# A change to a kernel

A Trainium2 kernel in Tile. Each change is traced through the code before it is run; then its result is given, and at the end why.

## The inputs

From the reference program:

~~~python
D_MODEL = 1024
BATCH = 1
SEQ = 512
DEPTH = 1
DEC_BATCH = 1
DEC_SEQ = 512
PAST_LEN = 128
MIX_WIDTH = D_MODEL
RET_WIDTH = MIX_WIDTH // 2
SSM_WIDTH = MIX_WIDTH - RET_WIDTH
RET_HEADS = 4
RET_HEAD_DIM = RET_WIDTH // RET_HEADS
RET_CHUNK = 128
ROPE_BASE = 10000.0
SSM_GROUP = 16
SSM_GROUPS = SSM_WIDTH // SSM_GROUP
SSM_STATE = 64
DT_MIN = 1e-3
DT_MAX = 1e-1
D_FF = 2816
CONV_WIDTH = 3
EPS = 1e-6
IN_WIDTH = 4 * RET_WIDTH + SSM_WIDTH
kernel_name = "hybrid_retention_s5_encoder"
_drawn_inputs = setup_inputs
def setup_inputs(seed: int = 0) -> dict:
    key = jax.random.key(seed)
    ks = jax.random.split(key, 24)
    f32 = jnp.float32
    nrm = lambda k, s, sc: jax.random.normal(k, s, f32) * sc
    n_idx = jnp.arange(SSM_STATE, dtype=f32)
    sdir = (DEPTH, 2, SSM_GROUPS)
    return {
        "x_prompt": jax.random.normal(ks[0], (BATCH, SEQ, D_MODEL), f32),
        "x_sample": jax.random.normal(ks[1], (DEC_BATCH, DEC_SEQ, D_MODEL), f32),
        "norm_mix": 1.0 + nrm(ks[2], (DEPTH, D_MODEL), 0.02),
        "w_in": nrm(ks[3], (DEPTH, D_MODEL, IN_WIDTH), D_MODEL ** -0.5),
        "ret_gn_gain": 1.0 + nrm(ks[4], (DEPTH, RET_WIDTH), 0.02),
        "s5_lambda_re": -0.5 + nrm(ks[5], sdir + (SSM_STATE,), 0.01),
        "s5_lambda_im": math.pi * n_idx + nrm(ks[6], sdir + (SSM_STATE,), 0.01),
        "s5_log_dt": jax.random.uniform(ks[7], sdir, f32, math.log(DT_MIN), math.log(DT_MAX)),
        "s5_B_re": nrm(ks[8], sdir + (SSM_STATE, SSM_GROUP), (2 * SSM_GROUP) ** -0.5),
        "s5_B_im": nrm(ks[9], sdir + (SSM_STATE, SSM_GROUP), (2 * SSM_GROUP) ** -0.5),
        "s5_C_re": nrm(ks[10], sdir + (SSM_GROUP, SSM_STATE), SSM_STATE ** -0.5),
        "s5_C_im": nrm(ks[11], sdir + (SSM_GROUP, SSM_STATE), SSM_STATE ** -0.5),
        "s5_D": nrm(ks[12], (DEPTH, SSM_WIDTH), 1.0),
        "s5_glu_w": nrm(ks[13], (DEPTH, SSM_WIDTH, SSM_WIDTH), SSM_WIDTH ** -0.5),
        "s5_glu_b": nrm(ks[14], (DEPTH, SSM_WIDTH), 0.01),
        "w_out": nrm(ks[15], (DEPTH, MIX_WIDTH, D_MODEL), MIX_WIDTH ** -0.5),
        "norm_ffn": 1.0 + nrm(ks[16], (DEPTH, D_MODEL), 0.02),
        "w_up": nrm(ks[17], (DEPTH, D_MODEL, 2 * D_FF), D_MODEL ** -0.5),
        "conv_w": nrm(ks[18], (DEPTH, CONV_WIDTH, 2 * D_FF), CONV_WIDTH ** -0.5),
        "conv_b": nrm(ks[19], (DEPTH, 2 * D_FF), 0.01),
        "w_down": nrm(ks[20], (DEPTH, D_FF, D_MODEL), D_FF ** -0.5),
        "norm_final": 1.0 + nrm(ks[21], (D_MODEL,), 0.02),
    }
def setup_inputs(seed=0):
    import zlib
    import numpy as np
    out = dict(_drawn_inputs(seed))
    spreads = {}
    factors = {'norm_mix': 2.988,
     'ret_gn_gain': 6.801,
     's5_lambda_re': 200.0,
     's5_C_im': 110.152,
     's5_glu_b': 189.086,
     'norm_ffn': 10.848,
     'conv_b': 21.665,
     'norm_final': 20.689,
     's5_lambda_im': 39.32,
     's5_log_dt': 40.664,
     's5_B_re': 55.352,
     's5_B_im': 52.728,
     's5_C_re': 64.0}
    for name, (base, spread) in spreads.items():
        noise = np.random.default_rng([zlib.crc32(name.encode()), seed]).standard_normal(out[name].shape)
        drawn = base * np.exp(spread * noise) if base else spread * noise
        out[name] = __import__('jax').numpy.asarray(drawn.astype(out[name].dtype))
    for name, factor in factors.items():
        out[name] = (out[name] * factor).astype(out[name].dtype)
    return out
~~~

## The kernel

This version passes the check below. Parts that the changes do not touch are left out, as marked.

~~~python
import math
from contextlib import ExitStack
import numpy as np
import concourse.bass as bass
import concourse.tile as tile
from concourse import mybir
from concourse._compat import with_exitstack
F32 = mybir.dt.float32
F32R = mybir.dt.float32r
I32 = mybir.dt.int32
AF = mybir.ActivationFunctionType
ALU = mybir.AluOpType
PSUM = bass.MemoryType.PSUM
DRAM = bass.MemoryType.DRAM
P = 128
NK = 8
NT = 1024
NH = 4
NG = 32
NF = 22
# ... lines 21 to 35 left out
def trunk_kernel(ctx: ExitStack, tc: tile.TileContext, xT, w_in, w_out, w_up, w_dn, w_glu, vec, s5p, s5d, cst, gain, outT):
    nc = tc.nc
    V, A, G, T = nc.vector, nc.scalar, nc.gpsimd, nc.tensor
    cp = ctx.enter_context(tc.tile_pool(name="cp", bufs=1))
    wp = ctx.enter_context(tc.tile_pool(name="wp", bufs=2))
# ... lines 41 to 44 left out
    def slot(dt, name):
        return gp.tile([P, NT], dt, tag="g", name=name)
    def bank(tag, name):
        return pp.tile([P, 512], F32, tag="pb", name=name, bufs=8)
    def mm(out, lhsT, rhs, start, stop):
        T.matmul(out, lhsT, rhs, start=start, stop=stop, skip_group_check=True)
    def mm3(out, aH, aL, bH, bL, start, stop):
        mm(out, aH, bH, start, False)
        mm(out, aH, bL, False, False)
        mm(out, aL, bH, False, stop)
    def tt(out, a, b, op, eng=None):
        (eng or V).tensor_tensor(out=out, in0=a, in1=b, op=op)
    def ts(out, a, s1, op0, s2=None, op1=None):
# ... lines 58 to 61 left out
    def stt(out, a, s, b, op0, op1):
        V.scalar_tensor_tensor(out=out, in0=a, scalar=s, in1=b, op0=op0, op1=op1)
    def act(out, a, func=AF.Copy, **kw):
        A.activation(out=out, in_=a, func=func, **kw)
    def hs(h, n=P):
        return slice(h * n, (h + 1) * n)
    def wsplit(raw, name, low=None, alloc=None):
        wH = alloc(F32R, f"{name}_H") if alloc else wp.tile([P, NT], F32R, tag="wH", name=f"{name}_H")
        wL = alloc(F32R, f"{name}_L") if alloc else wp.tile([P, NT], F32R, tag="wL", name=f"{name}_L")
        act(wH, raw)
        tt(wL, raw, wH[:, :].bitcast(F32), ALU.subtract, low or G)
        return wH, wL
    def wload(src, name):
        raw = wp.tile([P, NT], F32, tag="raw", name=f"{name}_r")
        nc.sync.dma_start(out=raw, in_=src)
        return raw
    def wchunk(src, name, low=None, alloc=None):
        return wsplit(wload(src, name), name, low, alloc)
    def rsqrt(dst, src, scale, tmp=None, v=None, t=None):
# ... lines 81 to 85 left out
        for _ in range(3):
# ... lines 87 to 91 left out
    ones = cp.tile([P, P], F32, name="ones")
# ... lines 93 to 96 left out
    gmix, gffn, gfin = vecs[:, 0:8], vecs[:, 8:16], vecs[:, 16:24]
    glub = vecs[:, 24:28]
    cw = vecs[:, 28:28 + 132].rearrange("p (j f) -> p j f", j=3)
    cb = vecs[:, 160:204]
# ... lines 101 to 109 left out
    s1 = s5.enter_context(tc.tile_pool(name="s1", bufs=1))
    early = ExitStack()
    pq = early.enter_context(tc.tile_pool(name="pq", bufs=1))
# ... lines 113 to 115 left out
    def load_x(kf):
        raw = pq.tile([P, NT], F32, tag="xraw", name=f"x{kf}_r", bufs=4)
        nc.sync.dma_start(out=raw, in_=xT[kf])
        xraw[kf] = raw
    def split_x(kf):
        raw = xraw[kf]
        h, lo_ = slot(F32R, f"x{kf}_H"), slot(F32R, f"x{kf}_L")
        act(h, raw, scale=gmix[:, kf:kf + 1])
# ... lines 124 to 126 left out
    def square_x(kf):
        raw = xraw.pop(kf)
        if kf == 0:
            act(sqs, raw, AF.Square)
        else:
            sq = pq.tile([P, NT], F32, tag="sq", name=f"sq{kf}", bufs=2)
# ... lines 133 to 143 left out
        elif (j, part) not in wi:
            wi[j, part] = wchunk(w_in[2 * j + part], f"wi{j}_{part}", V if j == 0 else None)
    def project(j, kind, evac, hook=None, mid=None):
        banks = []
        for kf in range(NK):
# ... lines 149 to 155 left out
            wH, wL = wi[j, kf // 4]
# ... lines 157 to 174 left out
    def evac_u(hh):
        def f(i, ps):
            if i == 0:
                u_all.extend(slot(F32, f"u_all{2 * hh + n}") for n in range(2))
            if i % 2 or hh == 0:
                for n in range(2):
                    act(u_all[2 * hh + n][:, :].rearrange("p (g i c) -> p g i c", g=8, i=8)[:, :, 7 - i, :],
                        ps[:, hs(n)].rearrange("p (g c) -> p g c", g=8), scale=rr[:, i:i + 1])
            else:
                for n in range(2):
                    ts(u_all[2 * hh + n][:, :].rearrange("p (g i c) -> p g i c", g=8, i=8)[:, :, 7 - i, :],
                       ps[:, hs(n)].rearrange("p (g c) -> p g c", g=8), rr[:, i:i + 1], ALU.mult)
        return f
    def spill(dst, t, b, hh):
        for m in range(2):
            nc.sync.dma_start(out=dst[b // 2 - 1 + m, :, :, hs(hh, 256)],
                              in_=t[:, hs(m, 512)].rearrange("p (b f) -> p b f", b=2))
    def evac_v(hh):
        stage = [None]
        def f(b, ps):
            if b % 4 == 0:
                stage[0] = slot(F32, f"vst{hh}{b}")
            act(stage[0][:, hs(b % 4, 256)], ps, scale=rr[:, 8 + b:9 + b])
# ... lines 198 to 200 left out
    def evac_g(hh):
        stage = [None, None]
        def f(b, ps):
            if b % 4 == 0:
                stage[0], stage[1] = slot(F32, f"gst{hh}{b}"), slot(F32, f"gth{hh}{b}")
            t, th_ = stage[0][:, hs(b % 4, 256)], stage[1][:, hs(b % 4, 256)]
            act(th_, ps, AF.Tanh, scale=hr[:, b:b + 1])
            stt(t, ps, hr[:, b:b + 1], gains[:, hs(hh, 256)], ALU.mult, ALU.mult)
            stt(t, th_, 1.0, t, ALU.add, ALU.mult)
# ... lines 210 to 214 left out
    def evac_rot(kind, hh):
        def f(b, ps):
            rp, trigr = rpool
            if (kind, b) not in rot:
                rot[kind, b] = rp.tile([P, 512], F32, tag="rot", name=f"rot_{kind}{b}", bufs=17)
            t1 = rp.tile([P, 256], F32, tag="rt1", name=f"rt1_{kind}{b}{hh}", bufs=2)
            t2 = rp.tile([P, 256], F32, tag="rt2", name=f"rt2_{kind}{b}{hh}", bufs=2)
            swp = with_free(ps, 64, [[128, 2], [-64, 2], [1, 64]])
            cc = with_free(trigr[:, b, 0:64], 0, [[0, 4], [1, 64]])
            ss = with_free(trigr[:, b, 64:192], 0, [[0, 2], [64, 2], [1, 64]])
            tt(t1[:, :].rearrange("p (h d) -> p h d", h=4), ps.rearrange("p (h d) -> p h d", h=4), cc, ALU.mult)
            tt(t2[:, :].rearrange("p (h x d) -> p h x d", h=2, x=2), swp, ss, ALU.mult)
            tt(rot[kind, b][:, hs(hh, 256)], t1[:, :], t2[:, :], ALU.add, G)
        return f
    NS = 2 * NG
# ... lines 230 to 233 left out
    def s5_params():
# ... lines 235 to 237 left out
        def load_bc():
            for j, n in enumerate(("b_re", "b_im", "c_re", "c_im")):
                bst.append(slot(F32, n))
                nc.sync.dma_start(out=bst[j], in_=s5p[:, 3 * NS + j * NT:3 * NS + (j + 1) * NT])
        def sm(name):
            return pq.tile([P, NS], F32, tag=name, name=name)
        def horner(out, x, coefs):
            ts(out, x, coefs[0], ALU.mult)
            yield
            for c in coefs[1:]:
                stt(out, out, c, x, ALU.add, ALU.mult)
                yield
        def nearest(out, x, m):
            ts(out, x, m, ALU.mult)
            yield
            ts(out, out, RND, ALU.add)
            yield
            ts(out, out, RND, ALU.subtract)
            yield
        def exp_parts(x, hi_, kf, r, e):
# ... lines 258 to 260 left out
            stt(r, kf, -LN2_HI, x, ALU.mult, ALU.add)
            yield
            stt(r, kf, -LN2_LO, r, ALU.mult, ALU.add)
            yield
            yield from horner(e, r, [1.0 / 5040, 1.0 / 720, 1.0 / 120, 1.0 / 24, 1.0 / 6, 0.5, 1.0])
        def pow2(p, k):
            ts(p, k, 127.0, ALU.add, 8388608.0, ALU.mult)
            return p[:, :].bitcast(F32)
        def both(*gens):
            gens = list(gens)
            while gens:
                for g in list(gens):
                    try:
                        next(g)
# ... lines 275 to 286 left out
        stt(dt, e, 1.0, q, ALU.add, ALU.mult)
        yield
        xr, th = sm("xr"), sm("th")
        mag, em1, k1, k2 = sm("mag"), sm("em1"), sm("k1"), sm("k2")
        h2, sn, cs_ = sm("h2"), sm("sn"), sm("cs")
        s2, ct, st = sm("s2"), sm("ct"), sm("st")
        den, cr, ci, t0 = sm("den"), sm("cr"), sm("ci"), sm("t0")
        tt(xr, lre, dt, ALU.mult)
        stt(th, lim, 0.5, dt, ALU.mult, ALU.mult)
        yield
        def magnitude():
            yield from exp_parts(xr, 0.0, kf, r, e)
# ... lines 299 to 302 left out
            ts(k2, q3, 1.0, ALU.subtract)
            yield
            tt(mag, em1, q3, ALU.add)
            yield
            tt(em1, em1, k2, ALU.add)
            yield
        def angle():
            yield from nearest(k1, th, INV_PI)
            for c in (PI_1, PI_2, PI_3):
                stt(th, k1, -c, th, ALU.mult, ALU.add)
# ... lines 313 to 319 left out
            stt(sn, sn, 1.0, th, ALU.add, ALU.mult)
            yield
            ts(cs_, cs_, 1.0, ALU.add)
            yield
            stt(s2, sn, 2.0, sn, ALU.mult, ALU.mult)
            yield
            stt(st, sn, 2.0, cs_, ALU.mult, ALU.mult)
            yield
            ts(ct, s2, -1.0, ALU.mult, 1.0, ALU.add)
            yield
        def denominator():
# ... lines 331 to 334 left out
            tt(den, den, t0, ALU.add)
            yield
            V.reciprocal(out=den, in_=den)
# ... lines 338 to 345 left out
        V.memset(PR[:, 0, :], 1.0)
        V.memset(PI[:, 0, :], 0.0)
# ... lines 348 to 351 left out
        tt(nr, nr, s2, ALU.subtract)
        ni = PI[:, 1, :]
        def coefficients():
# ... lines 355 to 360 left out
            tt(cr, cr, t0, ALU.add)
# ... lines 362 to 366 left out
            tt(ci, ci, k1, ALU.subtract)
# ... lines 368 to 370 left out
        def doubling():
            for n in (1, 2, 4):
# ... lines 373 to 383 left out
                tt(orr, orr, tq[:, :n, :], ALU.subtract)
                yield
                tt(oi, oi, tq2[:, :n, :], ALU.add)
                yield
        yield from both(coefficients(), doubling())
        Vp = s1.tile([P, NS, NJ], F32, name="Vp")
        Wp = s1.tile([P, NS, NJ], F32, name="Wp")
        for d in range(2):
            gs = slice(d * NG, (d + 1) * NG)
            def src(x, rows):
# ... lines 394 to 397 left out
            act(Vp[lo, gs, :], src(PR, lo))
            act(Vp[hi, gs, :], src(PI, hi))
            act(Wp[lo, gs, :], src(PI, lo), scale=-1.0)
            act(Wp[hi, gs, :], src(PR, hi))
        a8r = s1.tile([P, NS, 2], F32, name="a8r")
        a8i = s1.tile([P, NS, 2], F32, name="a8i")
        for s in range(2):
            act(a8r[:, :, s], PR[:, 8, :])
            act(a8i[lo, :, s], PI[lo, 8, :])
            act(a8i[hi, :, s], PI[hi, 8, :], scale=-1.0)
        b_re, b_im, c_re, c_im = bst
        bbr, bbi = slot(F32, "bbr"), slot(F32, "bbi")
# ... lines 410 to 412 left out
        tt(as3(bbi), crb, as3(b_im), ALU.mult, G)
        tt(as3(bbr), crb, as3(b_re), ALU.mult)
        tt(as3(b_im), cib, as3(b_im), ALU.mult)
        tt(as3(b_re), cib, as3(b_re), ALU.mult, G)
        tt(bbr, bbr, b_im, ALU.subtract)
        tt(bbi, bbi, b_re, ALU.add)
        for t in (c_re, c_im):
            act(t[hi], t[hi], scale=-1.0)
        s5t.update(Vp=Vp, Wp=Wp, a8r=a8r, a8i=a8i, bbr=bbr, bbi=bbi, c_re=c_re, c_im=c_im)
    def s5_main():
        Vp, Wp, bbr, bbi, c_re, c_im = (s5t[n] for n in ("Vp", "Wp", "bbr", "bbi", "c_re", "c_im"))
        sp = s5.enter_context(tc.tile_pool(name="sp", bufs=1))
        bcat = sp.tile([P, NT + 16], F32, name="bcat")
        G.memset(bcat[:, NT:], 0.0)
        act(bcat[lo, 0:NT], bbr[lo])
        act(bcat[hi, 0:NT], bbi[hi])
# ... lines 429 to 432 left out
        G.memset(Xv[:, 0, :, :, 0], 0.0)
        G.memset(Xv[:, 1, :, :, 63], 0.0)
        def powers(coef_a, coef_b, gd0, j0, nj, name, eng):
            out = sp.tile([P, 4, nj, 16], F32, tag=f"pw{nj}", name=name, bufs=4)
            tmp = sp.tile([P, 4, nj, 16], F32, tag=f"pt{nj}", name=name + "t", bufs=1)
# ... lines 438 to 442 left out
            tt(o, o, t, ALU.add, eng)
            return out
        U = []
        def u_transposes():
            for n in range(8):
                if n % 2 == 0:
                    U.append(slot(F32, f"U{n // 2}"))
                ps = bank("ps", f"pu{n}")
                for j in range(4):
                    T.transpose(ps[:, hs(j)], u_all[n // 2][:, (n % 2) * 512 + j * P:(n % 2) * 512 + (j + 1) * P], ident)
                act(U[n // 2][:, hs(n % 2, 512)], ps)
# ... lines 454 to 456 left out
        def s_pieces():
            pcs = [(d, n) for n in range(8) for d in range(2)]
            bp, ls = {}, {}
            def tr(k):
                d, n = pcs[k]
                pt = bank("ps", f"pbt{d}{n}")
                for j in range(4):
                    T.transpose(pt[:, hs(j)], bp[k][:, j, :, :].rearrange("p a b -> p (a b)"), ident)
                ls[k] = sp.tile([P, 512], F32, tag="ls", name=f"ls{d}{n}", bufs=2)
                act(ls[k], pt)
            def sm_(k):
                d, n = pcs[k]
                px = bank("ps", f"px{d}{n}")
                for j in range(4):
                    mm(px[:, hs(j)], ls[k][:, hs(j)], Ug(4 * n + j), j == 0, True)
                act(Xv[:, d, 4 * n:4 * n + 4, :, (1 - d):(64 - d)],
                    px[:, :].rearrange("p (g s k) -> p g s k", g=4, s=2)[:, :, :, d:63 + d])
            for k in range(len(pcs) + 3):
                if k < len(pcs):
                    d, n = pcs[k]
                    bp[k] = powers(bbr, bbi, d * NG + 4 * n, d, 8, f"bp{d}{n}", V)
# ... lines 478 to 482 left out
        def scan():
# ... lines 484 to 488 left out
            for s in range(1, 63):
                t1 = sp.tile([P, 2, NS], F32, tag="t1", name=f"t1_{s}", bufs=2)
                t2 = sp.tile([P, 2, NS], F32, tag="t2", name=f"t2_{s}", bufs=2)
                tt(t1, ar, xs(full, s, 63 - s), ALU.mult)
                tt(t2[lo], ai[hi], xs(hi, s, 63 - s), ALU.mult)
                tt(t2[hi], ai[lo], xs(lo, s, 63 - s), ALU.mult)
                tt(t1, t1, xs(full, s + 1, 62 - s), ALU.add)
                tt(xs(full, s + 1, 62 - s), t1, t2, ALU.add)
                yield
        def taps():
            for b in range(4):
                cpw = {}
                for n in range(2):
                    for d in range(2):
                        c_ = powers(c_re, c_im, d * NG + 8 * b + 4 * n, 0, NJ, f"cz{d}{b}{n}", G)
# ... lines 504 to 507 left out
                    if n == 0:
                        pz = bank("ps", f"pz{b}")
                    for j in range(4):
                        g = 8 * b + 4 * n + j
                        q_, x_ = (g % 8) // 2, g % 2
                        rows = slice(32 * q_, 32 * q_ + 32)
                        mm(pz[rows, x_ * 240:x_ * 240 + 128], bcat[:, 512 + g * 16:512 + g * 16 + 32],
                           cpw[n, 1][:, j, 1:9, :].rearrange("p a b -> p (a b)"), x_ == 0, False)
                        mm(pz[rows, x_ * 240 + 112:x_ * 240 + 240], bcat[:, g * 16:g * 16 + 32],
                           cpw[n, 0][:, j, 0:8, :].rearrange("p a b -> p (a b)"), False, True)
                Z = sp.tile([P, 480], F32, tag="z", name=f"Z{b}", bufs=1)
                act(Z, pz[:, 0:480])
                zt = Z[:, :].rearrange("p (x w c) -> p x w c", x=2, w=15)[:, :, 7, :]
                tt(zt, zt, Dd[:, b * 32:(b + 1) * 32].rearrange("p (x c) -> p x c", x=2), ALU.add, G)
# ... lines 522 to 525 left out
        def y_load(n):
            toep = slot(F32, f"toep{n}")
# ... lines 528 to 531 left out
            for d in range(2):
                t = slot(F32, f"cy{d}{n}")
                nc.sync.dma_start(out=t[:, :].rearrange("p (g w) -> p g w", g=8), in_=c_sp[d, n])
                cl.append(t)
            s5t["y", n] = toep, cl
        def y_out():
            prev = None
            def transposes(n, ysb):
                yt = slot(F32, f"yT{n}")
                for m in range(2):
                    pt = bank("ps", f"pyt{n}{m}")
                    for j in range(4):
                        T.transpose(pt[:, hs(j)], ysb[:, hs(4 * m + j)], ident)
                    V.tensor_copy(out=yt[:, :].rearrange("p (s i) -> p i s", i=8)[:, 4 * m:4 * m + 4, :],
                                  in_=pt[:, :].rearrange("p (i s) -> p i s", i=4))
                yT.append(yt)
            for n in range(4):
                toep, cl = s5t.pop(("y", n))
                if n < 3:
                    y_load(n + 1)
                ysb = slot(F32, f"ysb{n}")
                for m in range(2):
                    py = bank("ps", f"py{n}{m}")
                    for j in range(4):
                        g = 8 * n + 4 * m + j
                        out = py[:, hs(j)]
                        mm(out, Ug(g), toep[:, hs(4 * m + j)], j == 0, False)
                        for d in range(2):
                            mm(out, Xv[:, d, g, :, :].rearrange("p s k -> p (s k)"), cl[d][:, hs(4 * m + j)], False, d == 1)
                    act(ysb[:, :].rearrange("p (i g c) -> p g i c", g=8, i=8)[:, 4 * m:4 * m + 4],
                        py[:, :].rearrange("p (g i c) -> p g i c", g=4, i=8), AF.Gelu_apprx_tanh)
                    yield
                if prev:
                    transposes(*prev)
                prev = (n, ysb)
            yield
            transposes(*prev)
        return u_transposes, s_pieces, scan, taps, y_load, y_out
    clock = [0.0]
    def main_stream():
        def first(kf):
# ... lines 573 to 580 left out
        warm = bank("ps", "warm")
        for _ in range(T_WARM):
            mm(warm[:, 0:P], ones, ones, True, True)
        raw0 = wp.tile([P, NT], F32, tag="raw", name="wi0_0_r")
        nc.sync.dma_start(out=raw0[:, 0:256], in_=w_in[0, :, 0:256])
        load_x(0)
        nc.sync.dma_start(out=raw0[:, 256:NT], in_=w_in[0, :, 256:NT])
        for kf in range(1, 4):
            load_x(kf)
        w0 = [wp.tile([P, NT], F32R, tag="w" + n, name="wi0_0_" + n) for n in "HL"]
        def first_w(c):
            act(w0[0][:, c], raw0[:, c])
            tt(w0[1][:, c], raw0[:, c], w0[0][:, c].bitcast(F32), ALU.subtract)
        first_w(slice(0, 256))
        split_x(0)
        first_w(slice(256, NT))
        wi[0, 0] = w0
        g0_ = project(0, "u", evac_u(0), hook=first)
        for kf in range(NK):
            yield next(g0_)
        def token_scale():
            pr = bank("ps", "pr")
            for i in range(8):
                mm(pr[:, i:i + 1], x_block(sqs, "u", i), ones[:, 0:1], i == 0, True)
                mm(pr[:, 8 + i:9 + i], x_block(sqs, "c", i), ones[:, 0:1], False, True)
            rsqrt(rr[:, :], pr[:, 0:16], 1.0 / NT, cp)
# ... lines 607 to 609 left out
        yield next(g1_)
        yield from g0_
        u_done.append(0)
        yield from g1_
        u_done.append(1)
# ... lines 615 to 618 left out
        yield from project(6, "c", lambda b, ps: pend.append((b, ps)))
    pend = []
    def s5_stream():
# ... lines 622 to 625 left out
        for _ in s5_params():
# ... lines 627 to 632 left out
        streams.append((max(t, clock[0]), taps_stream(taps)))
        k = 0
        for half, t0 in ((0, T_U0), (1, T_U1)):
# ... lines 636 to 639 left out
            for _ in range(4):
                next(gens)
# ... lines 642 to 644 left out
            while k < (11 if half == 0 else 19):
                next(sps)
# ... lines 647 to 651 left out
        for _ in scan():
# ... lines 653 to 659 left out
        for _ in y_out():
# ... lines 661 to 664 left out
    def taps_stream(taps):
        t = clock[0]
        for _ in taps():
            t += T_TC
            yield t
        taps_done.append(1)
# ... lines 671 to 673 left out
    while more or streams:
        if more:
            cost = next(todo, None)
# ... lines 677 to 680 left out
        while True:
# ... lines 682 to 684 left out
            it = min(due, key=lambda x: x[0])
            streams.remove(it)
            nt = next(it[1], None)
            if nt is not None:
                streams.append((nt, it[1]))
    s5.close()
    ret = ExitStack()
    rp = ret.enter_context(tc.tile_pool(name="rp", bufs=1))
    trig = slot(F32, "trig")
# ... lines 694 to 698 left out
    xi = slot(F32, "xi")
# ... lines 700 to 707 left out
    def rtile(tag, bufs, name, dt=F32):
        return rp.tile([P, 512], dt, tag=tag, name=name, bufs=bufs)
    ev = evac_rot("k", 0)
    for b, ps in pend:
        ev(b, ps)
    vch, Rst = {}, {}
    def load_v(s):
        for c2 in range(2):
            vt = slot(F32, f"vt{s}{c2}")
            nc.sync.dma_start(out=vt, in_=v_sp[2 * s + c2].rearrange("p b f -> p (b f)"))
            vch[s, 2 * c2], vch[s, 2 * c2 + 1] = vt[:, 0:512], vt[:, 512:1024]
    def kv_states(s):
        if True:
            Rs = [slot(F32, f"R{s}{n}") for n in range(3)]
            prev = {}
            for n in range(3):
                for tag, zc, order in (("f", 0, [0, 1, 2, 3]), ("b", 4, [3, 2, 1, 0])):
                    c = order[n]
                    kz = rtile("kz", 2, f"kz{tag}{s}{c}")
                    tt(hview(kz[:, :]), hview(rot["k", 4 * s + c][:, :]), bh(zt_[:, zc:zc + 4]), ALU.mult, G)
                    if n:
                        dec = rtile("misc", 2, f"dec{tag}{s}{c}")
                        tt(hview(dec[:, :]), hview(prev[tag]), bh(zt_[:, 8:12]), ALU.mult, G)
                    yield
                    pk = bank("ps", f"pk{tag}{s}{c}")
                    for h in range(NH):
                        mm(pk[:, hs(h)], kz[:, hs(h)], vch[s, c][:, hs(h)], h == 0, True)
                    st_ = Rs[n][:, hs(zc // 4, 512)]
                    if n == 0:
                        act(st_, pk)
                    else:
                        tt(st_, dec[:, :], pk[:, :], ALU.add)
                    prev[tag] = st_
                    Rst[s, tag, order[n + 1]] = st_
        yield
    def run(*gens):
# ... lines 744 to 750 stand in the diff
            h_, l_ = slot(F32R, f"y{n}_H"), slot(F32R, f"y{n}_L")
            act(h_, yT[n])
            tt(l_, yT[n][:, :], h_[:, :].bitcast(F32), ALU.subtract, G if n % 2 else V)
            yH.append(h_)
            yL.append(l_)
    def glu(o):
        if o == 0:
            wg[1] = wchunk(w_glu[1], "wg1")
        if o == 2:
# ... lines 760 to 767 stand in the diff
                ws = slice(oo * 512 + kb * P, oo * 512 + (kb + 1) * P)
                mm3(pg, wH[:, ws], wL[:, ws], yH[kb][:, fs], yL[kb][:, fs], kb == 0, kb == 3)
# ... lines 770 to 778 stand in the diff
    kvs = kv_states(0)
    for kf, _ in enumerate(project(9, "c", evac_rot("q", 1))):
        next(kvs, None)
        if 3 <= kf < 7:
            glu_split(kf - 3)
    run(kvs)
    rt = {}
    def stage_a(b):
        qk_t = [rtile("rot", 17, f"{kind}T{b}") for kind in "qk"]
        for j, kind in enumerate("qk"):
            pt = bank("pm", f"ptr{kind}{b}")
            for h in range(NH):
                T.transpose(pt[:, hs(h)], rot[kind, b][:, hs(h)], ident)
            act(qk_t[j], pt)
        c = b % 4
        qf = qb = None
        if c > 0:
            qf = rtile("qf", 2, f"qf{b}")
            tt(qf[:, :], qk_t[0][:, :], xi[:, 0:512], ALU.mult, G)
# ... lines 798 to 800 left out
        rt[b] = qk_t, qf, qb
    def stage_b(b):
        qk_t, qf, qb = rt[b]
        pst = bank("ps", f"pst{b}")
        for h in range(NH):
            mm(pst[:, hs(h)], qk_t[1][:, hs(h)], qk_t[0][:, hs(h)], h == 0, True)
        st = rtile("st", 2, f"st{b}")
        tt(st[:, :], pst[:, :], dmask[:, :], ALU.mult)
        rt[b] = st, qf, qb
    osb, ssq, rsq, gts = {}, {}, {}, {}
    def stage_c(b):
        s, c = divmod(b, 4)
        st, qf, qb = rt.pop(b)
        if b % 2 == 0:
            ssq[b // 2] = rp.tile([P, 8], F32, tag="ss", name=f"ss{b}", bufs=2)
# ... lines 816 to 818 left out
        po = bank("ps", f"po{b}")
        for h in range(NH):
            mm(po[:, hs(h)], st[:, hs(h)], vch[s, c][:, hs(h)], h == 0, False)
            if qf is not None:
                mm(po[:, hs(h)], qf[:, hs(h)], Rst[s, "f", c][:, hs(h)], False, qb is None)
            if qb is not None:
                mm(po[:, hs(h)], qb[:, hs(h)], Rst[s, "b", c][:, hs(h)], False, True)
        oc = osb[b]
        V.tensor_copy(out=oc, in_=po)
        junk = rtile("misc", 2, f"junk{b}")
        for h in range(NH):
            act(junk[:, hs(h)], po[:, hs(h)], AF.Square, accum_out=ssq[b // 2][:, 4 * (b % 2) + h:4 * (b % 2) + h + 1])
    def stage_d(s):
        rsq[s] = rp.tile([P, 8], F32, tag="rs", name=f"rs{s}", bufs=2)
        rsqrt(rsq[s][:, :], ssq[s][:, :], 1.0 / P, rp)
    def stage_e(b):
        s, c = divmod(b, 4)
        oc = osb[b]
        gt = gts[b]
        if b % 2:
            for h in range(NH):
                act(oc[:, hs(h)], oc[:, hs(h)], scale=rsq[b // 2][:, 4 * (b % 2) + h:4 * (b % 2) + h + 1])
            tt(oc, oc[:, :], gt[:, :], ALU.mult, G)
            return
        for h in range(NH):
            stt(oc[:, hs(h)], oc[:, hs(h)], rsq[b // 2][:, 4 * (b % 2) + h:4 * (b % 2) + h + 1], gt[:, hs(h)], ALU.mult, ALU.mult)
    def stage_f(b):
        oc = osb[b]
        pt = bank("pm", f"prt{b}")
# ... lines 848 to 869 stand in the diff
        if 0 <= step - 1 < 8:
            stage_b(step - 1)
        next(kvs, None)
        if step > 1:
            stage_c(step - 2)
            next(kvs, None)
        if step in (3, 5, 7):
            stage_d(step // 2 - 1)
            stage_e(step - 3)
            stage_e(step - 2)
        if step in (5, 6, 7, 8):
            stage_f(step - 5)
    wo[1] = wchunk(w_out[1], "wo1")
    stage_c(7)
# ... lines 884 to 1015 stand in the diff
            aH, aL = acts[fb]
            mm3(pd, wH[:, hs(o)], wL[:, hs(o)], aH[:, cs], aL[:, cs], start and fb == fbs[0], stop and fb == fbs[-1])
    def final(q):
        qs = hs(q, 256)
        sq3 = slot(F32, f"sq3{q}")
        for o in range(8):
            sq = sq3[:, 0:256] if o == 0 else sq3[:, 768:NT] if o == 7 else sq3[:, hs(1 + o % 2, 256)]
            act(sq, acc[o][:, qs], AF.Square)
            if 0 < o < 7:
                tt(sq3[:, 0:256], sq3[:, 0:256], sq, ALU.add, G)
            yield
        yield
        pr = bank("ps", f"pr3{q}")
        for i in range(2):
            mm(pr[:, i:i + 1], sq3[:, hs(i)], ones[:, 0:1], i == 0, False)
        for i in range(2):
            mm(pr[:, i:i + 1], sq3[:, hs(6 + i)], ones[:, 0:1], False, True)
        rt_ = cp.tile([P, 2], F32, tag="rt3", name=f"rt3{q}", bufs=2)
        rsqrt(rt_[:, :], pr[:, 0:2], 1.0 / NT, cp)
        rb = []
        for i in range(2):
            rb.append(cp.tile([P, P], F32, tag="rb", name=f"rb3{q}{i}", bufs=4))
            ts(rb[i], ones, rt_[:, i:i + 1], ALU.mult)
        for o in range(8):
            act(acc[o][:, qs], acc[o][:, qs], scale=gfin[:, o:o + 1])
            if o % 4 == 3:
                yield
        pb = bank("ps", f"pb3{q}")
        for i in range(2):
            mm(pb[:, hs(i)], rb[i], ident, i == 0, True)
        R3 = sq3[:, 256:512]
        act(R3, pb[:, 0:256])
        for o in range(8):
            if o in (2, 4, 7):
                tt(acc[o][:, qs], acc[o][:, qs], R3, ALU.mult, G)
            else:
                tt(acc[o][:, qs], pb[:, 0:256], acc[o][:, qs], ALU.mult)
            nc.sync.dma_start(out=outT[o, :, qs], in_=acc[o][:, qs])
            if o % 4 == 3:
                yield
# ... lines 1056 to 1065 stand in the diff
    for q in (2, 3):
# ... lines 1067 to 1073 stand in the diff
                next(g_, None)
# ... lines 1075 to 1080 stand in the diff
T_U1 = 48.0
T_SP = 2.0
T_SC = 1.37
# ... lines 1084 to 1090 stand in the diff
    n = np.arange(P)
    c = np.zeros((P, 2444), f)
    c[:, 0:128] = np.eye(P, dtype=f)
    inv = (f(10000.0) ** (-np.arange(64, dtype=f) / f(64))).astype(f)
    t = (np.arange(4)[None, :] * P + n[:, None]).astype(f)
    ang = t[:, :, None] * inv[None, None, :]
    sn = np.sin(ang)
    c[:, 128:896] = np.concatenate([np.cos(ang), -sn, sn], -1).reshape(P, 768)
    lg = np.log1p(-2.0 ** (-5.0 - np.arange(NH)))
    sc = 128.0 ** -0.5
    diff = np.abs(n[:, None] - n[None, :])
    c[:, 896:1408] = (np.exp(lg[None, :, None] * diff[:, None, :]) * sc).reshape(P, 512)
    c[:, 1408:1920] = np.exp(lg[:, None] * (n + 1.0)[None, :]).reshape(1, 512)
    c[:, 1920:2432] = np.exp(lg[:, None] * (128.0 - n)[None, :]).reshape(1, 512)
    c[:, 2432:2436] = np.exp(lg[None, :] * (127.0 - n)[:, None]) * sc
# ... lines 1106 to 1108 left out
def _arrange(a):
    c = np.ascontiguousarray
    x = np.concatenate([a["x_prompt"], a["x_sample"]], 0)
    x = x.reshape(NT, NK, P).transpose(1, 2, 0)
# ... lines 1113 to 1115 left out
    w_in = w[order].reshape(20, P, NT)
    def tiles(m, nb):
        return m.reshape(-1, P, nb, P).transpose(2, 1, 0, 3).reshape(nb, P, -1)
    w_glu = tiles(a["s5_glu_w"][0], 4).reshape(2, 2, P, 512).transpose(0, 2, 1, 3).reshape(2, P, NT)
# ... lines 1120 to 1128 left out
    ldt = np.broadcast_to(a["s5_log_dt"][0].reshape(1, 64), (P, 64))
    bb = [dup(a[n][0].transpose(2, 0, 1, 3).reshape(64, NT)) for n in ("s5_B_re", "s5_B_im")]
    cc = [dup(a[n][0].transpose(3, 0, 1, 2).reshape(64, NT)) for n in ("s5_C_re", "s5_C_im")]
    s5p = np.concatenate([lam(a["s5_lambda_re"]), lam(a["s5_lambda_im"]), ldt] + bb + cc, 1)
    s5d = np.zeros((4, 32, 4, 2, 16), np.float32)
    d = a["s5_D"][0].reshape(4, 4, 2, 16)
    for k in range(16):
        s5d[:, k, :, :, k] = d[:, :, :, k].transpose(1, 0, 2)
    return {
        "xT": c(x), "w_in": c(w_in), "w_out": c(tiles(a["w_out"][0], 8)), "w_up": c(tiles(a["w_up"][0], 44)),
        "w_dn": c(a["w_down"][0].reshape(NF, P, NT)), "w_glu": c(w_glu), "vec": c(vec), "s5p": c(s5p),
        "s5d": c(s5d.reshape(P, 128)), "cst": _consts(),
        "gain": c(np.broadcast_to(a["ret_gn_gain"][0][None, :], (P, 512))),
    }
def kernel(**inputs):
# ... lines 1144 to 1150 stand in the diff
    with tile.TileContext(nc, schedule_with_timeline_sim=True) as tc:
        trunk_kernel(tc, *args)
    r = _run(nc, [{f"in_{n}": v for n, v in arrays.items()}], core_ids=[0])
    y = r.results[0]["out_T"].reshape(NT, 2, 512).transpose(1, 2, 0)
    return np.ascontiguousarray(y[0:1]), np.ascontiguousarray(y[1:2])
~~~

## The check

Each version is built for the chip and then run in the instruction-level simulator with its race detector on. The run must end, and the outputs must be finite and agree with the reference within bounds. A version can fail by a data race, a semaphore race, a deadlock, NaN or inf, wrong values, a read of memory that it has not written, or a refusal by the build. The simulator fills memory that was never written with NaN and refuses most reads of bytes that still belong to an earlier tile. Tile gives a tile its slot at its first write; tiles of one tag take their slots in the order in which the code first writes them, while other ready work may be reordered; a deadlock over slots is found when the kernel is built. The race detector takes semaphore waits and drains, with what follows from them, as order. Queue order serves between TensorE's matmuls and transposes, except in the row-tile case below; on another engine it does not order a compute instruction's write after an earlier compute instruction's read, whatever the distance. It also counts as data races, when nothing orders them, two engines on one PSUM bank and 32-partition quadrant, reads included; two matmuls from different row tiles of one tiling mode into one bank and quadrant; and two Pool instructions in which different Q7 cores both read or both write the same 16 partitions, the cores being counted from each operand's start partition. A wait on an engine's compute instruction covers its earlier compute instructions. Most reads of SBUF or PSUM bytes last written under another tensor's name are refused, padding included.

## Change 1, to the kernel above

~~~diff
--- before.py
+++ after.py
@@ -744,7 +744,10 @@
         for g in gens:
             for _ in g:
                 pass
-    catH, catL = [None] * 8, [None] * 8
+    cat = {}
+    def cat_hl(kb, s):
+        t = cat[kb, s]
+        return t[:, 0:512], t[:, 512:NT]
     yH, yL = [], []
     def glu_split(n):
         if True:
@@ -760,8 +763,9 @@
             wo[0] = wchunk(w_out[0], "wo0")
         wH, wL = wg[o // 2]
         oo = o % 2
-        catH[4 + o], catL[4 + o] = slot(F32R, f"cat{4 + o}_H"), slot(F32R, f"cat{4 + o}_L")
         for hf in range(2):
+            cat[4 + o, hf] = slot(F32R, f"cat{4 + o}{hf}")
+            cH, cL = cat_hl(4 + o, hf)
             fs = hs(hf, 512)
             pg = bank("pm", f"pg{o}{hf}")
             for kb in range(4):
@@ -770,9 +774,9 @@
             th_ = rtile("misc", 2, f"glt{o}{hf}")
             act(th_, pg, AF.Tanh, scale=0.5, bias=hglub[:, o:o + 1])
             stt(th_, th_, 1.0, yT[o][:, fs], ALU.add, ALU.mult)
-            act(catH[4 + o][:, fs], th_, scale=0.5)
-            stt(catL[4 + o][:, fs], th_, 0.5, catH[4 + o][:, fs].bitcast(F32), ALU.mult, ALU.subtract)
-    wo, pwo = {}, {}
+            act(cH, th_, scale=0.5)
+            stt(cL, th_, 0.5, cH.bitcast(F32), ALU.mult, ALU.subtract)
+    wo = {}
     run(project(7, "c", evac_rot("k", 1)))
     load_v(0)
     run(project(8, "c", evac_rot("q", 0)))
@@ -848,22 +852,23 @@
         for h in range(NH):
             T.transpose(pt[:, hs(h)], oc[:, hs(h)], ident)
         for h in range(NH):
-            act(catH[h][:, hs(b)], pt[:, hs(h)])
-            tt(catL[h][:, hs(b)], pt[:, hs(h)], catH[h][:, hs(b)].bitcast(F32), ALU.subtract)
+            cH, cL = (x[:, hs(b % 4)] for x in cat_hl(h, b // 4))
+            act(cH, pt[:, hs(h)])
+            tt(cL, pt[:, hs(h)], cH.bitcast(F32), ALU.subtract)
     for o in range(4):
         glu(o)
     for h in range(NH):
-        catH[h], catL[h] = slot(F32R, f"cat{h}_H"), slot(F32R, f"cat{h}_L")
+        for s in range(2):
+            cat[h, s] = slot(F32R, f"cat{h}{s}")
     load_v(1)
     kvs = kv_states(1)
-    def out_mm(o, kbs):
+    pwo = {}
+    def out_mm(o, s, kbs=(4, 5, 6, 7, 0, 1, 2, 3)):
         wH, wL = wo[o]
-        for hf in range(2):
-            fs = hs(hf, 512)
-            if (o, hf) not in pwo:
-                pwo[o, hf] = bank("pm", f"pw{o}{hf}")
-            for kb in kbs:
-                mm3(pwo[o, hf], wH[:, hs(kb)], wL[:, hs(kb)], catH[kb][:, fs], catL[kb][:, fs], kb == 4, kb == 3)
+        if (o, s) not in pwo:
+            pwo[o, s] = bank("pm", f"pw{o}{s}")
+        for kb in kbs:
+            mm3(pwo[o, s], wH[:, hs(kb)], wL[:, hs(kb)], *cat_hl(kb, s), kb == 4, kb == 3)
     for step in range(9):
         if step < 8:
             stage_a(step)
@@ -884,132 +889,225 @@
     stage_d(3)
     stage_e(6)
     stage_e(7)
-    out_mm(0, range(4, 8))
+    out_mm(0, 0)
     stage_f(4)
     stage_f(5)
-    out_mm(1, range(4, 8))
+    out_mm(1, 0)
     stage_f(6)
     stage_f(7)
     ret.close()
     g2 = ctx.enter_context(tc.tile_pool(name="g2", bufs=G2SLOTS))
     def slot2(dt, name):
         return g2.tile([P, NT], dt, tag="g2", name=name)
-    acc, x2H, x2L = [], [], []
-    def token_rsqrt(sq, name, hf):
-        pr = bank("ps", f"pr{name}{hf}")
-        for i in range(4):
-            mm(pr[:, i:i + 1], sq[:, hs(4 * hf + i)], ones[:, 0:1], i == 0, True)
-        rt_ = cp.tile([P, 4], F32, tag="rt", name=f"rt{name}{hf}", bufs=2)
+    acc = [slot(F32, f"acc{o}") for o in range(8)]
+    halves = [hs(0, 512), hs(1, 512)]
+    def token_rsqrt(parts, name):
+        pr = bank("ps", f"pr{name}")
+        for n, sq in enumerate(parts):
+            for i in range(4):
+                mm(pr[:, i:i + 1], sq[:, hs(i)], ones[:, 0:1], n + i == 0, n == len(parts) - 1)
+        rt_ = cp.tile([P, 4], F32, tag="rt", name=f"rt{name}", bufs=2)
         rsqrt(rt_[:, :], pr[:, 0:4], 1.0 / NT, cp)
         rb = []
         for i in range(4):
-            rb.append(cp.tile([P, P], F32, tag="rb", name=f"rb{name}{hf}{i}", bufs=4))
+            rb.append(cp.tile([P, P], F32, tag="rb", name=f"rb{name}{i}", bufs=4))
             ts(rb[i], ones, rt_[:, i:i + 1], ALU.mult)
         yield
-        pb = bank("ps", f"pb{name}{hf}")
+        pb = bank("ps", f"pb{name}")
         for i in range(4):
             mm(pb[:, hs(i)], rb[i], ident, i == 0, True)
         yield pb
-    upw = {}
-    sq2 = slot(F32, "sq2")
+    sqt = {}
+    def out_block(o, s):
+        fs = halves[s]
+        xr_ = slot(F32, f"xr{o}{s}")[:, 0:512]
+        nc.sync.dma_start(out=xr_, in_=xT[o][:, fs])
+        out_mm(o, s)
+        tt(acc[o][:, fs], pwo.pop((o, s))[:, :], xr_, ALU.add)
+        first, last = (0, 7) if s == 0 else (2, 1)
+        if o == first:
+            sqt[s] = slot(F32, f"sqt{s}")
+            act(sqt[s][:, 0:512], acc[o][:, fs], AF.Square)
+        else:
+            sq = sqt[s][:, 512:NT]
+            act(sq, acc[o][:, fs], AF.Square)
+            if o != last:
+                tt(sqt[s][:, 0:512], sqt[s][:, 0:512], sq, ALU.add, G)
+    def norm_parts(s):
+        return token_rsqrt([sqt[s][:, 0:512], sqt[s][:, 512:NT]], f"2{s}")
+    def halved(t):
+        return t[:, 0:512], t[:, 512:NT]
+    def hl(dst, src, low=None):
+        h_, l_ = halved(dst)
+        act(h_, src)
+        tt(l_, src, h_.bitcast(F32), ALU.subtract, low or G)
+    tl = []
+    def xtile(name):
+        tl.append(name)
+        return (slot2 if len(tl) <= G2SLOTS else slot)(F32R, name)
+    TM = {}
+    def normal(dst, kb, s, pb):
+        stt(dst, acc[kb][:, halves[s]], gffn[:, kb:kb + 1], pb[:, :], ALU.mult, ALU.mult)
+    ups = [(f, k) for f in range(NF) for k in (0, 1, 2, 3, 4, 5, 6)]
+    ORDER = ("11", "T2", "21", "T3", "T1", "T4", "22")
+    upr, upc, ups_ = {}, {}, {}
+    def up_raw(f, i):
+        if f < NF and (f, i) not in upr:
+            upr[f, i] = wload(w_up[f + NF * i], f"wu{f}{i}")
+    ncomb = [0]
+    def up_comb(f, k):
+        if f >= NF or (f, k) in upc:
+            return
+        up_raw(f, 0)
+        a11, a12 = halved(upr[f, 0])
+        if k == 0:
+            src = a11
+        elif k == 2:
+            src = a12
+        else:
+            up_raw(f, 1)
+            a21, a22 = halved(upr[f, 1])
+            if f not in ups_:
+                ups_[f] = slot(F32, f"us{f}")
+                s1, s2 = halved(ups_[f])
+                tt(s1, a21, a22, ALU.add, G)
+                tt(s2, s1, a11, ALU.subtract, G)
+            s1, s2 = halved(ups_[f])
+            if k == 3:
+                tt(a21, a11, a21, ALU.subtract, G)
+            if k == 6:
+                tt(s2, a12, s2, ALU.subtract, G)
+            src = {1: s2, 3: a21, 4: s1, 5: a22, 6: s2}[k]
+        ncomb[0] += 1
+        t = wp.tile([P, NT], F32R, tag="wH" if ncomb[0] % 2 else "wL", name=f"uc{f}{k}")
+        hl(t, src)
+        upc[f, k] = t
+        if k == 2 and f < PRE:
+            del upr[f, 0]
+    def product(f, k, out, start, stop):
+        wH, wL = halved(upc.pop((f, k)))
+        for i in range(4):
+            mm3(out, wH[:, hs(i)], wL[:, hs(i)], *halved(TM[ORDER[k], i]), start and i == 0, stop and i == 3)
+    val, gate, pbank = {}, {}, {}
+    def up_mm(f, k):
+        if k == 0:
+            val[f] = slot(F32, f"val{f}")
+        v0, v1 = halved(val[f])
+        if k == 1:
+            gate[f] = slot(F32, f"gate{f}")
+        if k > 0 and f in gate:
+            g0, g1 = halved(gate[f])
+        if k in (0, 1, 3, 4):
+            pbank[f, k] = bank("pm", f"pz{f}{k}")
+        home = {2: 0, 5: 3, 6: 4}.get(k, k)
+        b = pbank[f, home]
+        product(f, k, b, home == k, True)
+        if k == 0:
+            act(v1, b)
+        elif k == 1:
+            tt(v1, v1, b[:, :], ALU.add)
+        elif k == 2:
+            act(v0, b)
+        elif k == 3:
+            tt(g1, v1, b[:, :], ALU.add)
+        elif k == 4:
+            tt(g1, g1, b[:, :], ALU.add)
+        elif k == 5:
+            tt(g0, v1, b[:, :], ALU.add)
+        else:
+            tt(v1, v1, b[:, :], ALU.add)
+        if home != k or k == 1:
+            del pbank[f, home]
+    seq0 = None
+    for o in range(2, 8):
+        wo[o] = wchunk(w_out[o], f"wo{o}", V if o == 2 else None, slot2)
     for o in range(8):
-        xr_ = wload(xT[o], f"xr{o}")
-        if o == 7:
-            upw[0] = wchunk(w_up[0], "wu0")
-        if 0 < o < 7:
-            wo[o + 1] = wchunk(w_out[o + 1], f"wo{o + 1}", V if o == 1 else None)
-        out_mm(o, range(4) if o < 2 else [4, 5, 6, 7, 0, 1, 2, 3])
-        acc.append(slot(F32, f"acc{o}"))
-        alloc = slot2 if o < G2SLOTS // 2 else slot
-        h_, l_ = alloc(F32R, f"x2_{o}_H"), alloc(F32R, f"x2_{o}_L")
-        x2H.append(h_)
-        x2L.append(l_)
-        for hf in range(2):
-            fs = hs(hf, 512)
-            tt(acc[o][:, fs], pwo[o, hf][:, :], xr_[:, fs], ALU.add)
-        act(h_, acc[o], scale=gffn[:, o:o + 1])
-        stt(l_, acc[o], gffn[:, o:o + 1], h_[:, :].bitcast(F32), ALU.mult, ALU.subtract)
-        if o == 0:
-            act(sq2, acc[o], AF.Square)
-        else:
-            sq = slot(F32, f"sqo{o}")
-            act(sq, acc[o], AF.Square)
-            tt(sq2[:, :], sq2[:, :], sq[:, :], ALU.add, G)
-    R2 = slot(F32, "R2")
-    ups = [x for f in range(NF) for x in (f, NF + f)]
-    def up_mm(n):
-        fb = ups[n]
-        wH, wL = upw.pop(n)
-        if n % 4 in (1, 2):
-            down_load(2 * (n // 4) + n % 4 - 1)
-        if n + 1 < len(ups):
-            upw[n + 1] = wchunk(w_up[ups[n + 1]], f"wu{ups[n + 1]}")
-        pz = [bank("pm", f"pz{fb}{hf}") for hf in range(2)]
-        for hf in range(2):
-            fs = hs(hf, 512)
-            for kb in range(8):
-                mm3(pz[hf], wH[:, hs(kb)], wL[:, hs(kb)], x2H[kb][:, fs], x2L[kb][:, fs], kb == 0, kb == 7)
-        return fb, pz
-    def conv(fb, pz):
-        z = slot(F32, f"z{fb}")
-        c = slot(F32, f"c{fb}")
-        for hf in range(2):
-            tt(z[:, hs(hf, 512)], pz[hf][:, :], R2[:, hs(hf, 512)], ALU.mult)
-        act(c, z, AF.Identity, scale=cw[:, 1, fb:fb + 1], bias=cb[:, fb:fb + 1])
-        yield c
-        c2, z2 = (t[:, :].rearrange("p (s t) -> p s t", s=2) for t in (c, z))
-        stt(c2[:, :, 1:], z2[:, :, :-1], cw[:, 0, fb:fb + 1], c2[:, :, 1:], ALU.mult, ALU.add)
-        stt(c2[:, :, :-1], z2[:, :, 1:], cw[:, 2, fb:fb + 1], c2[:, :, :-1], ALU.mult, ALU.add)
-        if fb < NF:
-            cval[fb] = c
-            return
-        yield
-        act(c, c, AF.Gelu_apprx_tanh)
-        yield
-        cv = cval.pop(fb - NF)
-        tt(cv, cv[:, :], c[:, :], ALU.mult)
-        aH, aL = slot(F32R, f"a{fb}_H"), slot(F32R, f"a{fb}_L")
-        act(aH, cv)
-        yield
-        tt(aL, cv[:, :], aH[:, :].bitcast(F32), ALU.subtract)
-        acts[fb - NF] = aH, aL
-    cval = {}
-    acts = {}
-    dnw = {}
-    def down_load(fb):
-        raw = slot(F32, f"wd{fb}_r")
-        nc.sync.dma_start(out=raw, in_=w_dn[fb])
-        dnw[fb] = wsplit(raw, f"wd{fb}", None, slot)
-    def down(j, hf, side=None, after=None):
-        fs = hs(hf, 512)
-        for o in range(8):
-            pd = bank("ps", f"pd{j}{o}{hf}")
-            for n in range(2):
-                wH, wL = dnw[2 * j + n]
-                aH, aL = acts[2 * j + n]
-                mm3(pd, wH[:, hs(o)], wL[:, hs(o)], aH[:, fs], aL[:, fs], n == 0, n == 1)
+        if o < 2:
+            xr_ = None
+        out_block(o, 0)
+    n0 = norm_parts(0)
+    xf = [slot(F32, f"xf{i}") for i in range(4)]
+    for n, o in enumerate((2, 3, 4, 5, 6, 7, 0, 1)):
+        if n == 4:
+            wo[0] = wchunk(w_out[0], "wo0b")
+        if n == 5:
+            wo[1] = wchunk(w_out[1], "wo1b")
+        out_block(o, 1)
+        if n == 0:
+            next(n0)
+        if n == 1:
+            pb = next(n0)
+            for i in range(4):
+                for j in range(2):
+                    x_ = halved(xf[i])[j]
+                    normal(x_, i + 4 * j, 0, pb)
+                    TM[("11", "21")[j], i] = xtile(f"x{j + 1}1{i}")
+                    hl(TM[("11", "21")[j], i], x_)
+        if n == 6:
+            up_raw(0, 0)
+            up_comb(0, 0)
+    n1 = norm_parts(1)
+    next(n1)
+    seq = [(f, k) for f in range(PRE) for k in (0, 2)] + [(f, k) for f in range(PRE) for k in (1, 3, 4, 5, 6)]
+    seq += [(f, k) for f in range(PRE, NF) for k in range(7)]
+    def conv(f):
+        for z, fb in ((gate.pop(f), NF + f), (val.pop(f), f)):
+            c = slot(F32, f"c{fb}")
+            act(c, z, AF.Identity, scale=cw[:, 1, fb:fb + 1], bias=cb[:, fb:fb + 1])
+            c2, z2 = (t[:, :].rearrange("p (s t) -> p s t", s=2) for t in (c, z))
+            stt(c2[:, :, 1:], z2[:, :, :-1], cw[:, 0, fb:fb + 1], c2[:, :, 1:], ALU.mult, ALU.add)
+            stt(c2[:, :, :-1], z2[:, :, 1:], cw[:, 2, fb:fb + 1], c2[:, :, :-1], ALU.mult, ALU.add)
+            if fb >= NF:
+                act(c, c, AF.Gelu_apprx_tanh)
+                cg = c
+        tt(c, c[:, :], cg[:, :], ALU.mult)
+        alloc = slot2 if f >= NF - 2 else slot
+        aH, aL = alloc(F32R, f"a{f}_H"), alloc(F32R, f"a{f}_L")
+        act(aH, c)
+        tt(aL, c[:, :], aH[:, :].bitcast(F32), ALU.subtract)
+        acts[f] = aH, aL
+    acts, dnw = {}, {}
+    def down_load(f):
+        alloc = slot2 if f >= NF - 2 else slot
+        raw = slot(F32, f"wd{f}_r")
+        nc.sync.dma_start(out=raw, in_=w_dn[f])
+        dnw[f] = wsplit(raw, f"wd{f}", None, alloc)
+    def down(f, items):
+        wH, wL = dnw[f]
+        aH, aL = acts[f]
+        for o, s in items:
+            fs = halves[s]
+            pd = bank("ps", f"pd{f}{o}{s}")
+            mm3(pd, wH[:, hs(o)], wL[:, hs(o)], aH[:, fs], aL[:, fs], True, True)
             tt(acc[o][:, fs], pd[:, :], acc[o][:, fs], ALU.add)
-            if after:
-                after(o)
-            if side and o > 0:
-                next(side, None)
-    R2h = [token_rsqrt(sq2, "2", hf) for hf in range(2)]
-    prev = None
-    for n in range(2 * NF):
-        fb, pz = up_mm(n)
+    for n, (f, k) in enumerate(seq):
         if n == 0:
-            for g_ in R2h:
-                next(g_)
-        if n == 1:
-            for hf in range(2):
-                act(R2[:, hs(hf, 512)], next(R2h[hf]))
-        if prev:
-            run(conv(*prev))
-        prev = (fb, pz)
-        if n % 4 == 0 and 0 < n < 2 * NF - 4:
-            for hf in range(2):
-                down(n // 4 - 1, hf)
-    run(conv(*prev))
+            pb = next(n1)
+            for i in range(4):
+                b11, b21 = halved(xf[i])
+                ta, tb = slot(F32, f"ta{i}"), slot(F32, f"tb{i}")
+                b12, b22 = halved(ta)
+                t3, t2 = halved(tb)
+                normal(b12, i, 1, pb)
+                normal(b22, i + 4, 1, pb)
+                tt(t3, b22, b12, ALU.subtract, G)
+                tt(b12, b12, b11, ALU.subtract)
+                tt(t2, b22, b12, ALU.subtract)
+                tt(b21, b21, t2, ALU.subtract, G)
+                for key, src, low in (("T2", t2, V), ("T3", t3, None), ("T1", b12, None), ("T4", b21, None), ("22", b22, None)):
+                    TM[key, i] = xtile(f"{key}_{i}")
+                    hl(TM[key, i], src, low)
+        for m in range(n, min(n + LOOK + 1, len(seq))):
+            up_comb(*seq[m])
+        up_mm(f, k)
+        if k == 6:
+            conv(f)
+            if f < NF - 3:
+                down_load(f)
+        if k >= 3 and f > 0 and f - 1 < NF - 3:
+            down(f - 1, [(o, s) for o in (2 * (k - 3), 2 * (k - 3) + 1) for s in range(2)])
+        if f == NF - 1 and k in (0, 2, 4):
+            down_load(NF - 3 + k // 2)
     def last_mm(pd, o, cs, fbs, start, stop):
         for fb in fbs:
             wH, wL = dnw[fb]
@@ -1056,10 +1154,10 @@
     h0 = hs(0, 512)
     pds = [bank("ps", f"pe{o}") for o in range(8)]
     for o in range(8):
-        last_mm(pds[o], o, h0, (18, 19), True, False)
+        last_mm(pds[o], o, h0, (NF - 3, NF - 2), True, False)
     fin = [final(0), final(1)]
     for o in range(8):
-        last_mm(pds[o], o, h0, (20, 21), False, True)
+        last_mm(pds[o], o, h0, (NF - 1,), False, True)
         tt(acc[o][:, h0], pds[o][:, :], acc[o][:, h0], ALU.add)
         for g_ in fin:
             next(g_, None)
@@ -1067,7 +1165,7 @@
         cur = final(q)
         for o in range(8):
             pd = bank("ps", f"pe{o}{q}")
-            last_mm(pd[:, 0:256], o, hs(q, 256), (18, 19, 20, 21), True, True)
+            last_mm(pd[:, 0:256], o, hs(q, 256), (NF - 3, NF - 2, NF - 1), True, True)
             tt(acc[o][:, hs(q, 256)], pd[:, 0:256], acc[o][:, hs(q, 256)], ALU.add)
             next(cur)
             for g_ in fin:
@@ -1075,6 +1173,8 @@
         fin.append(cur)
     for g_ in fin:
         run(g_)
+PRE = 3
+LOOK = 3
 T_WARM = 14
 T_PAR = 0.33
 T_U0 = 36.0
@@ -1084,7 +1184,7 @@
 T_TC = 5.0
 T_Y = 3.6
 GSLOTS = 26
-G2SLOTS = 16
+G2SLOTS = 22
 VEC_COLS = 204
 def _consts():
     f = np.float32
@@ -1144,7 +1244,7 @@
     import concourse.bacc as _bacc
     from concourse.bass_utils import run_bass_kernel_spmd as _run
     arrays = _arrange({k: np.asarray(v) for k, v in inputs.items()})
-    nc = _bacc.Bacc("TRN2", target_bir_lowering=False, num_devices=1)
+    nc = _bacc.Bacc("TRN2", target_bir_lowering=False, num_devices=1, dynamic_dma_scratch_size=1024)
     args = [nc.dram_tensor(f"in_{n}", v.shape, mybir.dt.from_np(v.dtype), kind="ExternalInput").ap()
             for n, v in arrays.items()]
     args.append(nc.dram_tensor("out_T", (NK, P, NT), F32, kind="ExternalOutput").ap())
~~~

### Trace

1. The diff in order.
   - `cat[kb, s]` replaces `catH`/`catL`: one F32R tile per token half, H in columns 0:512, L in 512:1024, tag g.
   - `glu` and `stage_f` write it; `out_mm(o, s)` reads it into one bank per (o, s).
   - `out_mm(0, 0)` and `out_mm(1, 0)` run before `stage_f(4..7)`.
   - `acc` is declared at once; `token_rsqrt` takes two square halves; `out_block` adds the residual.
   - The up-projection becomes seven products per f (`up_comb`, `up_mm`, `TM`), using tags wH, wL, raw, g, g2 and bank pairs.
   - `conv`, `down_load` and `down` work per f; the tail uses blocks 19, 20, 21.
   - G2SLOTS goes 16 to 22, and the DMA scratch is set to 1024.

2. cat writers. `glu(o)` writes `cat[4+o, hf]` for both hf. `stage_f(b)` writes 128 columns of H and L at `hs(b % 4)` of `cat[h, b // 4]`. By step 8, `stage_f(3)` is out, so all 512 H and L columns of `cat[0..3, 0]` exist before `out_mm(0, 0)`. The s=1 tiles are filled by `stage_f(4..7)`, before `out_block(.., 1)`. Every byte read is written under its own name.

3. Is `pwo[0, 0]` accumulated twice? `out_block(0, 0)` calls `out_mm` again on the same bank with all kbs. The first matmul again has `kb == 4`, hence start True; per the Trainium skill's PSUM page a `first_mm` clears the written bits of the bank and overwrites. The second pass replaces the first: wasted work, same value.

4. Squares. For s=0, o=0 writes the left half, o=1..6 add into it through the right half, and o=7 stays in the right. For s=1 the order 2..7,0,1 has first 2, last 1, which match. In `token_rsqrt`, only n=0,i=0 starts. Columns 1 to 3 find clear bits and overwrite, then n=1 adds into set bits. The sum covers all eight blocks.

5. Product algebra. A11, A12 are the val weights by contraction half; A21, A22 the gate weights. `s1`=A21+A22, `s2`=s1−A11, k=3 source is A11−A21, k=6 source is A12−s2. On x: T1=B12−B11, T3=B22−B12 (issued before b12 is overwritten), T2=B22−T1, T4=B21−T2.
   - k=0 gives v1=A11·B11. k=2 adds A12·B21 in the same bank: v0, val of half 0.
   - k=1 makes v1=P1+s2·T2. k=3 gives g1=v1+P7, k=4 adds s1·T1: gate of half 1.
   - k=5 adds A22·T4 to the P7 bank, g0=v1+bank: gate of half 0.
   - k=6 adds (A12−s2)·B22 to the s1·T1 bank and v1: val of half 1.
   Expanding g0: A11·B11+(s2+A22)·T2+(A11−A21)·T3−A22·T2+A22·B21 equals A21·B11+A22·B21. The signs hold. In the PRE order 0, 2, then 1, v1 is still P1 when k=1 comes.

6. Can an in-place update lose a source? k=3 overwrites `a21` after `s1` read it; k=6 overwrites `s2` after k=1 split it. Tile tracks both tiles, so these are ordered across Pool and Scalar.

7. wp slots. `wo0b` takes the `wo0` slot at n=4 and `wo1b` the `wo1` slot at n=5; their last readers were emitted in the s=0 pass. `uc00` at n=6 follows `out_block(0, 1)`, so `wo0b` is finished. Afterwards n..n+3 are outstanding, two wH and two wL, and the fifth is emitted after the product that frees the first. For raw, f=0,1,2 load one each, then (0,1) reloads `wu00` and adds `wu01`; all f=0 combinations precede (1,1). Two bufs serve.

8. g slots in the output projection. There are 16 cat, acc up to 8, `sqt0`, and one xr. At o=7: 16+7+1=24, xr makes 25, acc7 makes 26. That equals GSLOTS and does not exceed it. After this eight cat tiles free; at n=1 of the second pass xf brings it to about 8+8+2+4=22.

9. g slots in the MLP. 28 TM tiles, 22 in g2, leave 6 in g; with acc that is 14. At f=1, k=6: val1, val2, gate1, us2, a0 pair, wd0 pair make 22. c45 makes 23 and gate1 leaves; c1 makes 23, then val1 and c45 leave (21). The a1 pair makes 23, c1 leaves (22), raw, H, L make 25. A later trip such as f=10 has no val2 kind of carry and peaks at 24. No shortage.

10. g2 slots. wo2..7 take 12, x11 and x21 eight: 20. The other 14 reuse 2 free plus the 12 wo slots, whose last reads are in the n=0..5 blocks. Then `a20_H` wants a g2 slot while all 22 hold TM. Does (21, 0) depend on a20? Its product needs TM, `uc210` and `val21` only; `down(20)` is never emitted before the tail. Meanwhile g holds 14, a19 pair, c20, us21, val21, wd19 three: 22, with gate21, wd20_r, wd21_r reaching about 24. So (21, 0) can run ahead and release four x11 tiles, enough for the a20 and wd20 pairs; k=2 releases four more. The circle does not close, as other ready work may be reordered.

11. PSUM. In the up-projection, held banks are at most the pairs k=3 and k=4 plus working ones, out of 8; PRE closes each k=0 bank at k=2. The normal `stt` has one PSUM input, `pb`. Reads between two parts of a group are tracked by Tile.

12. Coverage of down. f=1..19 with k=3..6 covers o=0..7 of blocks 0..18; the tail covers 19, 20, 21, with `down_load` at k=0, 2, 4 of f=21. All 22 blocks are counted once.

13. Space. Fixed part: 26·4096+22·4096+6·4096=221184 bytes. Against 229376−1024, or about 228,200, about 7,000 bytes remain for cp. Visible there: ones 512, vecs 816, rb 2048, small tiles; ident and the rest are in lines left out, so the total cannot be formed. All printed DMAs are on sync, which by the skill's DMA page has no SBUF descriptor ring, so the small scratch starves nobody.

14. Names: `wu00_r` to `wu20_r` are used twice; each tile is written by its own DMA before reads. The Trainium skill does not say more. Accuracy: sums of few split terms keep the H/L precision, with modest growth.

15. Forecast: a pass. The riskiest new access is `a20_H` in a full g2 pool; it closes because `product(21, 0)` depends on nothing from conv(20). Residual risks are the hidden cp bytes and the builder's scheduling.

Verdict before the run: it passes the check (chance of passing: 77 in 100).

### Result

The version passed the check.

## Why change 1 passed

A near version deadlocked:

~~~text
DeadlockException: Deadlock detected!
Tile wu20_r_5677 (needed by I-5678, InstDMACopy from kernel.py::76) is waiting for a slot of tag 'raw' of pool 'wp' (bufs=2); all of that tag's slots are held by wu00_r_5489, wu10_r_5654.
If the tiles on a line above must be live at the same time, raise bufs= for their tag or give some of them another tag.
  line 1249, in kernel: with tile.TileContext(nc, schedule_with_timeline_sim=True) as tc:
~~~

From that version to this one:

~~~diff
--- before.py
+++ after.py
@@ -983,4 +983,6 @@
         hl(t, src)
         upc[f, k] = t
+        if k == 2 and f < PRE:
+            del upr[f, 0]
     def product(f, k, out, start, stop):
         wH, wL = halved(upc.pop((f, k)))
~~~

The place that the message names is tag `raw` of pool `wp`, with two slots. The sequence starts `(f, k) for f in range(PRE) for k in (0, 2)` and only later runs k = 1, 3, 4, 5, 6 for the same f.

In the near version `upr[f, 0]` stayed in the dictionary. The later `up_raw(f, 0)` for f=0 therefore loaded nothing, and the first `wu00_r` was still to be read by `ups_[0]`, k=3 and k=6. `wu10_r` was held the same way. The load for (2, 0) then needed a third slot, while the readers that would free one stand later in the code. The message says exactly this: `wu20_r_5677` waits, and the slots are "held by wu00_r_5489, wu10_r_5654".

Here `if k == 2 and f < PRE: del upr[f, 0]` makes the k=2 split the last reader of the first tile. (2, 0) can take the slot of `wu00_r`. At (0, 1), `up_raw(0, 0)` loads a fresh copy beside `wu01_r`, and f=0 finishes before f=1 reloads. Two raw tiles at a time are enough. The rule, tiles of a tag first written in code order, is a given of the check, and the message shows its effect.

On a chip. No chip run of this version is shown, and a pass in the simulator leaves that open.

The trace in hindsight. Step 7 decided it: it saw that (0, 1) "reloads `wu00`", but never quoted the `del`, and step 15 ranked `a20_H` as riskier.

False: step 1, both `out_mm` calls "run before `stage_f(4..7)`": `out_mm(1, 0)` follows `stage_f(4)` and `stage_f(5)`. Step 5, "(s2+A22)·T2": the code gives s2·T2, and only that yields A21·B11+A22·B21. Step 9, "c45": for f=1, `NF + f` is 23, so the tile is `c23`; the count stands.

Step 13 rested on left-out lines and step 10 on scheduler freedom; the build and pass settle both for this version. Step 9 left the n=0 block uncounted; the pass settles that too.

To carry over. When a change processes an item's first uses early and its other uses later, count the items whose load tile is still to be read against that tag's `bufs`, and find the line that drops or reloads the tile between the two phases.
